# Placement of the conformer convolution units among the projections, and of the first two loads of their inputs

A Trainium2 kernel in raw Bass, reviewed for correctness before it was run.

## The reference

~~~python
import math
import jax, jax.numpy as jnp
from jax import lax
import numpy as np
D_MODEL = 1024
BATCH = 1
SEQ = 2048
DEPTH = 1
CTX_LEN = 256
GRID_W = 64
W_LRU = D_MODEL // 2
W_POOL = D_MODEL // 4
W_CONF = D_MODEL // 4
W_MIX = W_LRU + W_POOL + W_CONF
LRU_HEADS = 8
LRU_HD = W_LRU // LRU_HEADS
LRU_CONV = 4
LRU_C = 8.0
POOL_WINDOWS = (2, 4, 8, 16)
POOL_GROUPS = len(POOL_WINDOWS)
POOL_GD = W_POOL // POOL_GROUPS
CONF_K = 31
IN_WIDTHS = (W_LRU, W_LRU, W_POOL, W_POOL, W_CONF, W_CONF, W_CONF)
N_IN = sum(IN_WIDTHS)
IN_SPLITS = tuple(int(v) for v in np.cumsum(IN_WIDTHS)[:-1])
EPS = 1e-6
LN_EPS = 1e-5
kernel_name = "hybrid_lru_pool_conformer_dit"
def rmsnorm(x, g):
    x32 = x.astype(jnp.float32)
    y = x32 * lax.rsqrt(jnp.mean(x32 * x32, axis=-1, keepdims=True) + EPS)
    return (y * g.astype(jnp.float32)).astype(x.dtype)
def pos_embed_2d(n):
    ROWS = n // GRID_W
    row = jnp.repeat(jnp.arange(ROWS, dtype=jnp.float32), GRID_W)
    col = jnp.tile(jnp.arange(GRID_W, dtype=jnp.float32), ROWS)
    q = D_MODEL // 4
    omega = 1.0 / (10000.0 ** (jnp.arange(q, dtype=jnp.float32) / q))
    def enc(p):
        ang = p[:, None] * omega[None, :]
        return jnp.concatenate([jnp.sin(ang), jnp.cos(ang)], axis=-1)
    return jnp.concatenate([enc(row), enc(col)], axis=-1)
def modulation(cond, w_mod, b_mod):
    m = jnp.dot(jax.nn.silu(cond), w_mod) + b_mod
    return jnp.split(m, 3, axis=-1)
def dwconv(x, w, b, pad_l, pad_r):
    C = x.shape[-1]
    y = lax.conv_general_dilated(
        x, w[:, None, :].astype(x.dtype), window_strides=(1,), padding=[(pad_l, pad_r)],
        dimension_numbers=('NWC', 'WIO', 'NWC'), feature_group_count=C)
    return y + b
def lru_coeffs(xc, wa, ba, wx, bx, lam):
    B_, N, _ = xc.shape
    xh = xc.reshape(B_, N, LRU_HEADS, LRU_HD)
    r = jax.nn.sigmoid(jnp.einsum('bnhi,hij->bnhj', xh, wa).reshape(B_, N, W_LRU) + ba)
    i = jax.nn.sigmoid(jnp.einsum('bnhi,hij->bnhj', xh, wx).reshape(B_, N, W_LRU) + bx)
    log_a = (-LRU_C * r.astype(jnp.float32)) * jax.nn.softplus(-lam.astype(jnp.float32))
    a = jnp.exp(log_a)
    mult = jnp.sqrt(-jnp.expm1(2.0 * log_a))
    b = mult * (i * xc).astype(jnp.float32)
    return a, b
def _combine(left, right):
    a_l, b_l = left
    a_r, b_r = right
    return a_l * a_r, a_r * b_l + b_r
def linear_scan(a, b, h0, reverse):
    if h0 is not None:
        idx = -1 if reverse else 0
        b = b.at[:, idx].add(a[:, idx] * h0)
    _, h = lax.associative_scan(_combine, (a, b), reverse=reverse, axis=1)
    return h
def lru_branch(vx, vc, conv_w, conv_b, wa, ba, wx, bx, lam):
    pl = LRU_CONV // 2
    pr = LRU_CONV - 1 - pl
    xc = dwconv(vx, conv_w, conv_b, pl, pr)
    cc = dwconv(vc, conv_w, conv_b, pl, pr)
    y_x = jnp.zeros(vx.shape, jnp.float32)
    y_c = jnp.zeros(vc.shape, jnp.float32)
    for d, rev in enumerate((False, True)):
        a_c, b_c = lru_coeffs(cc, wa[d], ba[d], wx[d], bx[d], lam[d])
        h_c = linear_scan(a_c, b_c, None, rev)
        h0 = h_c[:, 0] if rev else h_c[:, -1]
        a_x, b_x = lru_coeffs(xc, wa[d], ba[d], wx[d], bx[d], lam[d])
        h_x = linear_scan(a_x, b_x, h0, rev)
        y_x = y_x + h_x
        y_c = y_c + h_c
    return y_x.astype(vx.dtype), y_c.astype(vc.dtype)
def pool_mixer(v, pool_w, pool_scale):
    B_, N, _ = v.shape
    v32 = v.astype(jnp.float32)
    cs = jnp.concatenate([jnp.zeros((B_, 1, W_POOL), jnp.float32), jnp.cumsum(v32, axis=1)], axis=1)
    t = jnp.arange(N)
    outs = []
    for gi, w in enumerate(POOL_WINDOWS):
        lo = jnp.clip(t - w // 2, 0, N)
        hi = jnp.clip(t + w // 2, 0, N)
        sl = cs[..., gi * POOL_GD:(gi + 1) * POOL_GD]
        mean = (jnp.take(sl, hi, axis=1) - jnp.take(sl, lo, axis=1)) / (hi - lo).astype(jnp.float32)[:, None]
        outs.append(mean - v32[..., gi * POOL_GD:(gi + 1) * POOL_GD])
    d = jnp.stack(outs, axis=2).astype(v.dtype)
    y = jnp.einsum('bngi,gij->bngj', d, pool_w).reshape(B_, N, W_POOL)
    return y * pool_scale
def conformer_conv(v, gg, dw, dw_b, ln_g, ln_b, pw):
    z = v * jax.nn.sigmoid(gg)
    z = dwconv(z, dw, dw_b, CONF_K // 2, CONF_K // 2)
    z32 = z.astype(jnp.float32)
    mu = jnp.mean(z32, axis=-1, keepdims=True)
    var = jnp.mean(jnp.square(z32 - mu), axis=-1, keepdims=True)
    z = ((z32 - mu) * lax.rsqrt(var + LN_EPS) * ln_g.astype(jnp.float32) + ln_b.astype(jnp.float32)).astype(v.dtype)
    z = jax.nn.silu(z)
    return jnp.einsum('bnc,ce->bne', z, pw)
def merge_out(y_lru, g_lru, y_pool, g_pool, y_conf, g_conf, w_out):
    z = jnp.concatenate([y_lru * jax.nn.silu(g_lru), y_pool * jax.nn.silu(g_pool),
                         y_conf * jax.nn.silu(g_conf)], axis=-1)
    return jnp.einsum('bnm,md->bnd', z, w_out)
def setup_inputs(seed: int = 0) -> dict:
    key = jax.random.key(seed)
    ks = jax.random.split(key, 24)
    f32 = jnp.float32
    def nrm(k, shape, s):
        return jax.random.normal(k, shape, f32) * s
    L = DEPTH
    x = nrm(ks[0], (BATCH, SEQ, D_MODEL), 1.0)
    c = nrm(ks[1], (BATCH, D_MODEL), 1.0)
    ctx = nrm(ks[2], (BATCH, CTX_LEN, D_MODEL), 1.0)
    c_ctx = nrm(ks[3], (D_MODEL,), 1.0)
    w_mod = nrm(ks[4], (L, D_MODEL, 3 * D_MODEL), 0.5 * D_MODEL ** -0.5)
    b_mod = nrm(ks[5], (L, 3 * D_MODEL), 0.02)
    g_pre = 1.0 + nrm(ks[6], (L, D_MODEL), 0.05)
    w_in = nrm(ks[7], (L, D_MODEL, N_IN), D_MODEL ** -0.5)
    lru_conv_w = nrm(ks[8], (L, LRU_CONV, W_LRU), LRU_CONV ** -0.5)
    lru_conv_b = nrm(ks[9], (L, W_LRU), 0.02)
    lru_wa = nrm(ks[10], (L, 2, LRU_HEADS, LRU_HD, LRU_HD), LRU_HD ** -0.5)
    lru_ba = nrm(ks[11], (L, 2, W_LRU), 0.02)
    lru_wx = nrm(ks[12], (L, 2, LRU_HEADS, LRU_HD, LRU_HD), LRU_HD ** -0.5)
    lru_bx = nrm(ks[13], (L, 2, W_LRU), 0.02)
    a_pow = jax.random.uniform(ks[14], (L, 2, W_LRU), f32, 0.9, 0.999)
    s = a_pow ** (1.0 / LRU_C)
    lru_lambda = jnp.log(s) - jnp.log1p(-s)
    pool_w = nrm(ks[15], (L, POOL_GROUPS, POOL_GD, POOL_GD), POOL_GD ** -0.5)
    pool_scale = 1.0 + nrm(ks[16], (L, W_POOL), 0.1)
    conf_dw = nrm(ks[17], (L, CONF_K, W_CONF), CONF_K ** -0.5)
    conf_dw_b = nrm(ks[18], (L, W_CONF), 0.02)
    conf_ln_g = 1.0 + nrm(ks[19], (L, W_CONF), 0.05)
    conf_ln_b = nrm(ks[20], (L, W_CONF), 0.02)
    conf_pw = nrm(ks[21], (L, W_CONF, W_CONF), W_CONF ** -0.5)
    w_out = nrm(ks[22], (L, W_MIX, D_MODEL), W_MIX ** -0.5)
    g_post = 1.0 + nrm(ks[23], (L, D_MODEL), 0.05)
    return {"x": x, "c": c, "ctx": ctx, "c_ctx": c_ctx, "w_mod": w_mod, "b_mod": b_mod,
            "g_pre": g_pre, "w_in": w_in, "lru_conv_w": lru_conv_w, "lru_conv_b": lru_conv_b,
            "lru_wa": lru_wa, "lru_ba": lru_ba, "lru_wx": lru_wx, "lru_bx": lru_bx,
            "lru_lambda": lru_lambda, "pool_w": pool_w, "pool_scale": pool_scale,
            "conf_dw": conf_dw, "conf_dw_b": conf_dw_b, "conf_ln_g": conf_ln_g, "conf_ln_b": conf_ln_b,
            "conf_pw": conf_pw, "w_out": w_out, "g_post": g_post}
def reference(x, c, ctx, c_ctx, w_mod, b_mod, g_pre, w_in, lru_conv_w, lru_conv_b, lru_wa, lru_ba,
              lru_wx, lru_bx, lru_lambda, pool_w, pool_scale, conf_dw, conf_dw_b, conf_ln_g, conf_ln_b,
              conf_pw, w_out, g_post):
    n = x.shape[1]
    x = x + pos_embed_2d(n).astype(x.dtype)[None]
    for l in range(DEPTH):
        need_ctx = l < DEPTH - 1
        sh_x, sc_x, gt_x = modulation(c, w_mod[l], b_mod[l])
        sh_c, sc_c, gt_c = modulation(c_ctx, w_mod[l], b_mod[l])
        hx = rmsnorm(x, g_pre[l]) * (1 + sc_x[:, None, :]) + sh_x[:, None, :]
        hc = rmsnorm(ctx, g_pre[l]) * (1 + sc_c) + sh_c
        ux = jnp.einsum('bnd,de->bne', hx, w_in[l])
        vx_lru, gx_lru, vx_pool, gx_pool, vx_conf, ggx_conf, gx_conf = jnp.split(ux, IN_SPLITS, axis=-1)
        if need_ctx:
            uc = jnp.einsum('bnd,de->bne', hc, w_in[l])
            vc_lru, gc_lru, vc_pool, gc_pool, vc_conf, ggc_conf, gc_conf = jnp.split(uc, IN_SPLITS, axis=-1)
        else:
            vc_lru = jnp.einsum('bnd,de->bne', hc, w_in[l][:, :W_LRU])
        y_lru_x, y_lru_c = lru_branch(vx_lru, vc_lru, lru_conv_w[l], lru_conv_b[l], lru_wa[l], lru_ba[l],
                                      lru_wx[l], lru_bx[l], lru_lambda[l])
        y_pool_x = pool_mixer(vx_pool, pool_w[l], pool_scale[l])
        y_conf_x = conformer_conv(vx_conf, ggx_conf, conf_dw[l], conf_dw_b[l], conf_ln_g[l], conf_ln_b[l], conf_pw[l])
        o_x = merge_out(y_lru_x, gx_lru, y_pool_x, gx_pool, y_conf_x, gx_conf, w_out[l])
        if need_ctx:
            y_pool_c = pool_mixer(vc_pool, pool_w[l], pool_scale[l])
            y_conf_c = conformer_conv(vc_conf, ggc_conf, conf_dw[l], conf_dw_b[l], conf_ln_g[l], conf_ln_b[l], conf_pw[l])
            o_c = merge_out(y_lru_c, gc_lru, y_pool_c, gc_pool, y_conf_c, gc_conf, w_out[l])
            ctx = ctx + gt_c * rmsnorm(o_c, g_post[l])
        x = x + gt_x[:, None, :] * rmsnorm(o_x, g_post[l])
    return x
_drawn_inputs = setup_inputs
def setup_inputs(seed=0):
    import zlib
    import numpy as np
    out = dict(_drawn_inputs(seed))
    spreads = {}
    factors = {'ctx': 35.646,
     'c_ctx': 3.617,
     'b_mod': 2.855,
     'g_pre': 3.268,
     'lru_conv_b': 15.57,
     'lru_wa': 2.756,
     'lru_ba': 200.0,
     'lru_bx': 37.963,
     'pool_scale': 8.0,
     'conf_dw': 3.083,
     'conf_dw_b': 48.609,
     'conf_ln_g': 24.066,
     'conf_ln_b': 57.371,
     'conf_pw': 2.944,
     'g_post': 5.179}
    for name, (base, spread) in spreads.items():
        noise = np.random.default_rng([zlib.crc32(name.encode()), seed]).standard_normal(out[name].shape)
        drawn = base * np.exp(spread * noise) if base else spread * noise
        out[name] = __import__('jax').numpy.asarray(drawn.astype(out[name].dtype))
    for name, factor in factors.items():
        out[name] = (out[name] * factor).astype(out[name].dtype)
    return out
~~~

## The kernel before

This version deadlocked:

~~~text
DeadlockException: Deadlock detected!
simulate(): machine quiescent with 44 timeline(s) still parked — deadlock:
  core 0 I-1044: parked on SemWait { wait: SyncWait { sync_type: semaphore, id: 165, ant_name: Some("conf_glu"), wait_mode: sem_ge_imm, wait_value: Some(1), wait_reg: None }, receive_overhead_ns: 35 }
  core 0 I-1046: parked on DeviceAcquire { device: Engine { engine: Pool, component: WAIT_STAGE }, role: OTHER, parts: DeviceParts { mask: 65535, mode: 0 } }
  core 0 I-1049: parked on DeviceAcquire { device: Engine { engine: Pool, component: WAIT_STAGE }, role: OTHER, parts: DeviceParts { mask: 65535, mode: 0 } }
  core 0 I-2103: parked on SemWait { wait: SyncWait { sync_type: semaphore, id: 168, ant_name: Some("conf_in0"), wait_mode: sem_ge_imm, wait_value: Some(32), wait_reg: None }, receive_overhead_ns: 8 }
  core 0 I-2105: parked on DeviceAcquire { device: Engine { engine: Activation, component: WAIT_STAGE }, role: OTHER, parts: DeviceParts { mask: 65535, mode: 0 } }
  core 0 I-216: parked on SemWait { wait: SyncWait { sync_type: semaphore, id: 141, ant_name: Some("unit_evacuated"), wait_mode: sem_ge_imm, wait_value: Some(20), wait_reg: None }, receive_overhead_ns: 0 }
  core 0 I-3416: parked on SemWait { wait: SyncWait { sync_type: semaphore, id: 164, ant_name: Some("conf_sigmoid"), wait_mode: sem_ge_imm, wait_value: Some(1), wait_reg: None }, receive_overhead_ns: 7 }
[cut]
~~~

Parts that the change does not touch are left out, as marked.

~~~python
import concourse.bass as bass
from concourse import mybir
from contextlib import ExitStack
P = 128
D = 1024
SEQ = 2048
CTX = 256
KD = D // P
CH = 512
NCH = SEQ // CH
TPC = CH // P
NT_IN = 18
V_LRU, G_LRU, V_POOL, G_POOL, V_CONF, GG_CONF, G_CONF = 0, 4, 8, 10, 12, 14, 16
N_LRU = 4
CONF_K = 31
HALO = CONF_K // 2
PHASES = 8
NPH = SEQ // PHASES
GROUP_CH = P // PHASES
N_CONV = 256 // GROUP_CH
REACH = (HALO + PHASES - 1) // PHASES
SHIFTS = 2 * REACH + 1
PH = 8
EPS = 1e-6
LN_EPS = 1e-5
PAR = {}
_n = 0
for _name, _w in (("c", 16), ("b_mod", 16), ("g_pre", 8), ("lru_ba", 8), ("lru_bx", 8), ("lam", 8),
                  ("conv_w", 16), ("conv_b", 4), ("pool_scale", 2), ("conf_dw_b", N_CONV),
                  ("ln_g", 2), ("ln_b", 2), ("pool_edge", 32)):
    PAR[_name] = _n
    _n += _w
N_PAR = _n
ORDER = [0, 1, 12, 14, 13, 15, 2, 3, 8, 9, 4, 5, 6, 7, 10, 11, 16, 17]
PROJECTIONS = [(o, c) for c in range(NCH) for o in (0, 1)] + [(o, c) for o in range(2, NT_IN) for c in range(NCH)]
N_CU = N_LRU
CONV_FROM = 18
def unit_list():
    units, convs = [], 0
    for n, (o, c) in enumerate(PROJECTIONS):
        units.append((o, c))
        if n >= CONV_FROM and (n - CONV_FROM) % 2 == 0 and convs < N_CONV:
            units.append(("conv", convs))
            convs += 1
    return units
UNITS = unit_list()
CONV_AT = [UNITS.index(("conv", g)) for g in range(N_CONV)]
PROJ_AT = [UNITS.index(u) for u in PROJECTIONS]
CONV_TILES = (V_CONF, V_CONF + 1, GG_CONF, GG_CONF + 1)
def unit_of(tile, chunk):
    return N_CU + UNITS.index((ORDER.index(tile), chunk))
STEPS = N_LRU * (NCH + 1)
PIECES = ["ctx", 1, 0, NCH - 1, 2]
LAST_PIECE = [0, 3, 4, 4, 4]
LAST_USE = [0, 3, NCH, NCH, 3]
GATES_AFTER = [PROJ_AT[8 + 23 * q // 10] for q in range(STEPS)]
STEP_END = GATES_AFTER[1:] + [GATES_AFTER[-1] + 1]
def convs_in_step(q, lead):
    return [g for g in range(N_CONV) if GATES_AFTER[q] <= CONV_AT[g] - lead < STEP_END[q]]
SIDE_BEHIND = ("mu", "pmm", "pw", "pool")
SIDE_PIECES = 2
def splits_before(q):
    t, s = divmod(q, NCH + 1)
    return (2 * NCH + 1) * t + (2 * s - 1 if s else 0)
def mixer_kernel(nc, x, ctx, par, w_mod, b_gate, g_post, w_in, gate_w, pool_w, conv_dw, conf_pw, w_out,
                 pos_row, pos_col, u_dram, uc_dram, cv_dram, y_dram, out):
    f32 = mybir.dt.float32
    f32r = mybir.dt.float32r
    ACT = mybir.ActivationFunctionType
    ALU = mybir.AluOpType
    es = ExitStack()
    with es:
        base = (nc.sbuf_base + 31) // 32 * 32
        end = nc.sbuf_usable_end
        def at(name, shape, off, dt=f32):
            return nc.alloc_sbuf_tensor_at(name, shape, dt, offset=off)
        class Area:
            def __init__(self, off, limit):
                self.off, self.limit = off, limit
            def take(self, name, shape, dt=f32):
                t = at(name, shape, self.off, dt)
                n = 4
                for v in shape[1:]:
                    n *= v
                self.off += (n + 31) // 32 * 32
                assert self.off <= self.limit, (name, self.off, self.limit)
                return t
        fixed = Area(base, end)
        x0 = fixed.off
        xTh = fixed.take("xTh", [P, KD, SEQ], f32r)
        xTl = fixed.take("xTl", [P, KD, SEQ], f32r)
        w0 = fixed.off
        wh = fixed.take("wh", [P, 2, KD, P], f32r)
        wl = fixed.take("wl", [P, 2, KD, P], f32r)
        ustage = fixed.take("ustage", [P, 2, CH])
        prm = fixed.take("prm", [P, N_PAR])
        sml = fixed.take("sml", [P, 128])
        r0 = fixed.off
        wm = at("wm", [P, 8, KD, 256], x0)
        xg = at("xg", [P, KD, SEQ], x0 + 4 * KD * SEQ)
        wraw = at("wraw", [P, 2, KD, P], w0 + 4 * 2 * KD * P)
        c3 = (NCH - 1) * CH
        a2 = Area(r0, end)
        cbuf = a2.take("cbuf", [P, CTX // P, KD, P])
        hcl = a2.take("hcl", [P, KD, CTX], f32r)
        ewraw = at("ewraw", [P, 2, KD, P], a2.off)
        ewl = a2.take("ewl", [P, 2, KD, P], f32r)
        posr = a2.take("posr", [P, TPC, CH])
        posc = a2.take("posc", [P, CH])
        fbuf = a2.take("fbuf", [P, 4, CH])
        ident = a2.take("ident", [P, P])
        mrow = a2.take("mrow", [2, 2 * D])
        a3 = Area(r0, end)
        xc = a3.take("xc", [P, CTX + SEQ])
        yrow = a3.take("yrow", [P, SEQ])
        vbuf = a3.take("vbuf", [P, 2, 3 + CH])
        sph = a3.take("sph", [P, 2, CH], f32r)
        spl = a3.take("spl", [P, 2, CH], f32r)
        Ib = a3.take("Ib", [P, 2, CH])
        Ab = a3.take("Ab", [P, 2, CH])
        Qb = a3.take("Qb", [P, 2, CH])
        gwh = a3.take("gwh", [P, 4, P], f32r)
        gwl = a3.take("gwl", [P, 4, P], f32r)
        gwr = a3.take("gwr", [P, 4, 64])
        cwh = a3.take("cvwh", [P, SHIFTS, P], f32r)
        cwraw = at("cvwraw", [P, SHIFTS, P], a3.off)
        cwl = a3.take("cvwl", [P, SHIFTS, P], f32r)
        cg = at("cvg", [P, 2, NPH + 2 * REACH], a3.off)
        czh = a3.take("cvzh", [P, 2, NPH + 2 * REACH], f32r)
        cz = at("cvz", [P, 2, NPH + 2 * REACH], a3.off)
        czl = a3.take("cvzl", [P, 2, NPH + 2 * REACH], f32r)
        a4 = Area(r0, end)
        la = a4.take("la", [P, 2, CH])
        lq = a4.take("lq", [P, 2, CH])
        lr = a4.take("lr", [P, 2, 2, CH])
        lsh = a4.take("lsh", [P, 2, CH], f32r)
        lsl = a4.take("lsl", [P, 2, CH], f32r)
        ly = a4.take("ly", [P, 2, CH])
        lsd = a4.take("lsd", [P, CH])
        pyo = a4.take("pyo", [P, CH])
        pv = a4.take("pv", [P, CH + 2 * PH])
        pa = a4.take("pa", [P, CH + 2 * PH])
        pb = a4.take("pb", [P, CH + 2 * PH])
        pdh = a4.take("pdh", [P, CH], f32r)
        pdl = a4.take("pdl", [P, CH], f32r)
        py = a4.take("py", [P, CH])
        pwr = a4.take("pwr", [P, 2, P])
        pwh = a4.take("pwh", [P, 2, P], f32r)
        pwl = a4.take("pwl", [P, 2, P], f32r)
        pcwr = a4.take("pcwr", [P, 4, P])
        pcwh = a4.take("pcwh", [P, 4, P], f32r)
        pcwl = a4.take("pcwl", [P, 4, P], f32r)
        onesk = a4.take("onesk", [P, P])
        crep = a4.take("crep", [P, KD, P])
        a5 = Area(x0, w0)
        woh = a5.take("woh", [P, KD, D], f32r)
        wol = a5.take("wol", [P, KD, D], f32r)
        z1 = a5.off
        zh = a5.take("zh", [P, 2, KD, CH], f32r)
        zl = a5.take("zl", [P, 2, KD, CH], f32r)
        zsize = 4 * KD * CH
        wg = [at("wg0", [P, KD, CH], z1 + zsize), at("wg1", [P, KD, CH], z1 + 3 * zsize)]
        ab = Area(w0, r0)
        wor = ab.take("wor", [P, 2, D])
        yb = ab.take("yb", [P, 3, CH])
        gb = ab.take("gb", [P, 3, CH])
        a6 = Area(r0, end)
        xres = a6.take("xres", [P, 2, D])
        tout = a6.take("tout", [P, 2, D])
        sqj = a6.take("sqj", [P, D])
        gbc = a6.take("gbc", [P, D])
        gpo = a6.take("gpo", [P, D])
        posr2 = a6.take("posr2", [P, 2, CH])
        posc2 = a6.take("posc2", [P, CH])
        def col(i, n=1):
            return sml[:, i:i + n]
        cs = col(0, 16)
        mo = 16
        kn, kp, k2 = col(48, 8), col(56, 8), col(64, 8)
        epsc, lnepsc = col(72), col(73)
        sq2 = col(74, 8)
        ssq = col(82, 4)
        rst = col(86, 8)
        carry = col(94, 2)
        lt = col(96, 32)
        ss2, ssum, rs2, rr2 = lt[:, 0:2], lt[:, 2:3], lt[:, 3:4], lt[:, 4:5]
        def par_col(name, i=0, n=1):
            return prm[:, PAR[name] + i:PAR[name] + i + n]
        bank = [es.enter_context(nc.psum_tensor(f"bank{i}", [P, CH], f32)) for i in range(8)]
        pu = bank[0:2]
        gr = [bank[2:4], bank[6:8]]
        gi_ = bank[4:6]
        tp = bank[4:8]
        junk = bank[2:4]
        lmu, lvar, lpo, pmb = bank[2], bank[3], bank[4:6], bank[6:8]
        ob = [bank[2:4], bank[4:6], bank[6:8]]
        gob = bank[0:2]
        def sem(name):
            return es.enter_context(nc.semaphore(name))
        s_par, s_id, s_posc = sem("params_in"), sem("ident_ready"), sem("poscol_in")
        s_wm = [sem(f"wmod_in{m}") for m in range(8)]
        s_mrow, s_modT = sem("mod_rows"), sem("mod_turned")
        s_cs, s_mod, s_sc, s_kl = sem("silu_c"), sem("mod_psum"), sem("scales_ready"), sem("lru_consts")
        s_xin = [sem(f"x_in{g}") for g in range(NCH + 1)]
        s_pr, s_pad, s_pcd = sem("posrow_in"), sem("posrow_added"), sem("poscol_added")
        s_sqh, s_ssum, s_el = sem("squares_half"), sem("square_sums"), sem("exp_lam")
        s_oss = sem("out_square_sum")
        s_sq, s_sd, s_xh = sem("squares"), sem("rms_root"), sem("xhat_ready")
        s_tp, s_f, s_hh, s_hl = sem("transposed"), sem("modulated"), sem("hT_hi"), sem("hT_lo")
        s_wr, s_whi, s_wlo = [sem(f"w_raw_in{b}") for b in range(2)], sem("w_hi"), sem("w_lo")
        s_pu, s_ev = sem("unit_done"), sem("unit_evacuated")
        s_us = [sem(f"u_stored{b}") for b in range(2)]
        s_gz, s_gw, s_gwh, s_gwl = sem("gatew_zeroed"), sem("gatew_in"), sem("gatew_hi"), sem("gatew_lo")
        s_v, s_cv = [sem(f"v_in{b}") for b in range(2)], sem("convolved")
        s_sh, s_sl, s_pg, s_sig = sem("split_hi"), sem("split_lo"), sem("gates_done"), sem("sigmoids")
        s_aq, s_exp, s_m2, s_rt = sem("a_and_q"), sem("tanhs"), sem("one_minus_a2"), sem("roots")
        s_ix, s_st, s_ya, s_ys = sem("gated_input"), sem("scan_done"), sem("y_added"), sem("y_stored")
        s_czero, s_cgs, s_cz = sem("conf_zeroed"), sem("conf_sigmoid"), sem("conf_glu")
        s_czh, s_czl = sem("conf_z_hi"), sem("conf_z_lo")
        s_cl = [sem(f"conf_in{b}") for b in range(2)]
        s_cwr, s_cwhi, s_cwlo = sem("convw_in"), sem("convw_hi"), sem("convw_lo")
        s_dve = sem("dve_chain")
        s_pool = sem("pool_chain")
        s_tw, s_twz, s_twh, s_twl = sem("tailw_in"), sem("tailw_zero"), sem("tailw_hi"), sem("tailw_lo")
        s_la, s_mu, s_zc, s_lsq, s_var = sem("ln_in"), sem("ln_mean"), sem("ln_centred"), sem("ln_squares"), sem("ln_var")
        s_lsd, s_lzn, s_lsi, s_lhi, s_llo = sem("ln_root"), sem("ln_normed"), sem("ln_silu"), sem("ln_hi"), sem("ln_lo")
        s_lpw, s_lye, s_lys = sem("conf_product"), sem("conf_y"), sem("conf_y_stored")
        s_pa = sem("pair_sums")
        s_pvi, s_psm, s_pd, s_pdh, s_pdl = sem("pool_in"), sem("pool_sums"), sem("pool_diff"), sem("pool_hi"), sem("pool_lo")
        s_pmm, s_pye, s_pys = sem("pool_product"), sem("pool_y"), sem("pool_y_stored")
        s_wor, s_woh, s_wol = [sem(f"wo_in{b}") for b in range(2)], sem("wo_hi"), sem("wo_lo")
        s_cr, s_gmm, s_gbc, s_gpo = sem("c_repeated"), sem("gate_product"), sem("gate_row"), sem("gpost_in")
        s_wg = [sem(f"wgate_in{h}") for h in range(2)]
        s_yg = [sem(f"yg_in{b}") for b in range(3)]
        s_sg, s_z, s_zh, s_zl = sem("gate_silu"), sem("z_ready"), sem("z_hi"), sem("z_lo")
        s_om, s_osq, s_ort, s_ot = sem("out_product"), sem("out_squares"), sem("out_root"), sem("out_scaled")
        s_xr = [sem(f"xres_in{b}") for b in range(2)]
        s_xp, s_of = sem("xres_pos"), sem("out_final")
        s_out = [sem(f"out_stored{b}") for b in range(2)]
        s_p2c = sem("poscol2_in")
        block = es.enter_context(nc.Block())
        GROUPS = [("ctx", CTX // P)] + [(c, TPC) for c in range(NCH)]
        def tiles_before(g):
            return 0 if g == 0 else CTX // P + TPC * (g - 1)
        def group_cols(g):
            return (c3, c3 + CTX) if g == 0 else ((g - 1) * CH, g * CH)
        def rows(g, i, k0, k1):
            if g == 0:
                return cbuf[:, i, k0:k1, :]
            a = (g - 1) * CH + i * P
            return xg[:, k0:k1, a:a + P]
        def phases(ap, n):
            return ap.rearrange("p (j n) -> p j n", n=n)
        def by_phase(ap):
            return ap.rearrange("p (n j) -> p j n", j=PHASES)
        def low_place(g, k):
            return hcl[:, k, :] if g == 0 else xTl[:, k, (g - 1) * CH:g * CH]
        def slices(ap):
            return ap.rearrange("p (k j) -> p k j", j=P)
        def early_w(t):
            if t < 2:
                return wh[:, t], wl[:, t]
            a = c3 + CTX + (t - 2) * P
            return xTh[:, :, a:a + P], ewl[:, t - 2]
        W_JOBS = [(t, early_w(t)) for t in range(4)] + [(ORDER[o], (wh[:, o % 2], wl[:, o % 2])) for o in range(2, NT_IN)]
        def w_raw(w):
            return ewraw[:, w - 2] if w in (2, 3) else wraw[:, w % 2]
        LAST_OF = [max(n for n, (oo, c) in enumerate(UNITS) if oo == o) for o in range(NT_IN)]
        def w_slot_free(w):
            if w < 4:
                return 0
            return N_CU + LAST_OF[w - 4] + 1
        def w_job_of(o):
            return o if o < 2 else o + 2
        def step_chunks(s):
            return (None, None) if s == 0 else (s - 1, NCH - s)
        def xc_piece(c):
            return xc[:, 0:CTX] if c is None or c == "ctx" else xc[:, CTX + c * CH:CTX + (c + 1) * CH]
        LN_JOBS = list(range(NCH))
        POOL_JOBS = [(i, c) for c in range(NCH) for i in (0, 1)]
        rest = [("unit", n) for n in range(GATES_AFTER[-1] + 1, len(UNITS))]
        TAIL, rest = rest[:-6], rest[-6:]
        side = [("gate", 0)] + [(kind, k) for k in range(KD) for kind in ("wo", "item")]
        side[9:9], side[14:14] = [("gmm", 0)], [("gmm", 1)]
        for c in range(NCH + 1):
            now, before = c < NCH, c > 0
            steps = [("mu", c) if now else None, ("swish", c - 1) if before else None,
                     ("pmm", 2 * c - 1) if before else None, rest.pop(0) if rest and now else None,
                     ("pool", 2 * c) if now else None,
                     rest.pop(0) if rest and now else None, ("var", c) if now else None, ("pw", c - 1) if before else None,
                     ("pool", 2 * c + 1) if now else None, ("pmm", 2 * c) if now else None,
                     rest.pop(0) if rest and now else None]
            for token in [token for token in steps if token]:
                TAIL.append(token)
                if ("unit", len(UNITS) - 1) in TAIL and token[0] in SIDE_BEHIND:
                    TAIL += side[:SIDE_PIECES]
                    side = side[SIDE_PIECES:]
        TAIL += side
        assert not rest
        ITEMS = [(c, k) for c in range(NCH) for k in range(KD)]
        TILES = [(c, i) for c in range(NCH) for i in range(TPC)]
        STAGE5 = []
        for n, (c, i) in enumerate(TILES):
            STAGE5.append(("tile", n))
            if c + 1 < NCH:
                STAGE5 += [("item", (c + 1) * KD + m) for m in range(3 * i, min(3 * i + 3, KD))]
        @block.sync
        def _(sp):
            sp.dma_start(prm[:], par).then_inc(s_par, 16)
            def load_rows(g):
                src = ctx if g == 0 else x[(g - 1) * CH:g * CH, :]
                for i in range(GROUPS[g][1]):
                    sp.dma_start(rows(g, i, 0, KD), src[i * P:(i + 1) * P, :].rearrange("p (k j) -> p k j", j=P)).then_inc(s_xin[g], 16)
            def load_pos(g):
                if g >= 2:
                    sp.wait_ge(s_pad, TPC * (g - 1))
                sp.dma_start(posr[:], pos_row[g - 1]).then_inc(s_pr, 16)
            def load_w(w):
                if w >= 2:
                    sp.wait_ge(s_wlo, w - 1)
                if w_slot_free(w):
                    sp.wait_ge(s_pu, w_slot_free(w))
                sp.dma_start(w_raw(w), w_in[W_JOBS[w][0]]).then_inc(s_wr[w % 2], 16)
            def store_out(n):
                sp.wait_ge(s_of, n + 1)
                sp.dma_start(out[n * P:(n + 1) * P, :], tout[:, n % 2, :]).then_inc(s_out[n % 2], 16)
            for m in range(8):
                sp.dma_start(wm[:, m], w_mod[m]).then_inc(s_wm[m], 16)
                if m == 0:
                    load_w(0)
                if m == 1:
                    load_rows(0)
                if m == 3:
                    load_w(1)
                if m == 5:
                    load_rows(1)
                    load_pos(1)
                    sp.dma_start(posc[:], pos_col).then_inc(s_posc, 16)
            load_w(2)
            load_rows(2)
            load_pos(2)
            load_rows(3)
            load_w(3)
            load_rows(4)
            load_pos(3)
            def store_u(U):
                sp.wait_ge(s_ev, U + 1)
                o, c = UNITS[U - N_CU] if U >= N_CU else (None, None)
                if U < N_CU:
                    dst, src = uc_dram[U], ustage[:, U % 2, 0:CTX]
                elif o == "conv":
                    dst, src = cv_dram[c], ustage[:, U % 2, 0:NPH]
                elif ORDER[o] in CONV_TILES:
                    dst = phases(u_dram[ORDER[o]], NPH)[:, :, c * CH // PHASES:(c + 1) * CH // PHASES]
                    src = phases(ustage[:, U % 2, :], CH // PHASES)
                else:
                    dst, src = u_dram[ORDER[o], :, c * CH:(c + 1) * CH], ustage[:, U % 2, :]
                sp.dma_start(dst, src).then_inc(s_us[U % 2], 16)
            def load_conv_w(j):
                if j:
                    sp.wait_ge(s_pu, N_CU + CONV_AT[j - 1] + 1)
                sp.dma_start(cwraw[:], conv_dw[j]).then_inc(s_cwr, 16)
            def load_conv_z(j):
                if j < 2:
                    sp.wait_ge(s_czero, 2)
                else:
                    sp.wait_ge(s_pu, N_CU + CONV_AT[j - 2] + 1)
                half, rows_ = divmod(j, P // GROUP_CH)
                for tile, dst in ((V_CONF + half, cz), (GG_CONF + half, cg)):
                    for c in range(NCH):
                        U = unit_of(tile, c)
                        sp.wait_ge(s_us[U % 2], 16 * (U // 2 + 1))
                    src = u_dram[tile, rows_ * GROUP_CH:(rows_ + 1) * GROUP_CH, :].rearrange("c (j n) -> (c j) n", n=NPH)
                    sp.dma_start(dst[:, j % 2, REACH:REACH + NPH], src).then_inc(s_cl[j % 2], 16)
            def after_unit(n):
                for o in range(2, NT_IN):
                    if n == LAST_OF[o - 2]:
                        load_w(o + 2)
                for j in range(N_CONV):
                    if n == (CONV_AT[j - 2] if j >= 2 else CONV_AT[0] - 3 + j):
                        load_conv_z(j)
                    if n == (CONV_AT[j - 1] if j else CONV_AT[0] - 3):
                        load_conv_w(j)
            for U in range(N_CU):
                store_u(U)
            for n in range(GATES_AFTER[-1] + 1):
                if n == 0:
                    load_pos(4)
                store_u(N_CU + n)
                after_unit(n)
            def load_item(n):
                c, k = ITEMS[n]
                if n >= 3:
                    sp.wait_ge(s_zl, n - 2)
                if c == 0 and k == 4:
                    sp.wait_ge(s_pys, 32)
                if c == 0 and k == 6:
                    sp.wait_ge(s_lys, 32)
                sp.dma_start(yb[:, n % 3, :], y_dram[k, :, c * CH:(c + 1) * CH]).then_inc(s_yg[n % 3], 16)
                gt = (G_LRU + k) if k < 4 else (G_POOL + k - 4) if k < 6 else (G_CONF + k - 6)
                sp.dma_start(gb[:, n % 3, :], u_dram[gt, :, c * CH:(c + 1) * CH]).then_inc(s_yg[n % 3], 16)
            def load_wg(h):
                for m in range(2):
                    sp.dma_start(wg[h][:, :, m * 256:(m + 1) * 256], w_mod[8 + 2 * h + m]).then_inc(s_wg[h], 16)
            def load_wo(k):
                if k >= 2:
                    sp.wait_ge(s_wol, k - 1)
                sp.dma_start(wor[:, k % 2, :], w_out[k * P:(k + 1) * P, :]).then_inc(s_wor[k % 2], 16)
            for kind, n in TAIL:
                if kind == "gate":
                    sp.wait_ge(s_pu, N_CU + len(UNITS))
                    sp.wait_ge(s_wlo, len(W_JOBS))
                    sp.wait_ge(s_ys, 64 * N_LRU)
                    for b in range(2):
                        sp.wait_ge(s_us[b], 16 * (N_CU + len(UNITS)) // 2)
                    load_wo(0)
                    load_item(0)
                    load_wo(1)
                    load_item(1)
                    load_item(2)
                    load_wg(0)
                if kind == "wo" and n + 2 < KD:
                    load_wo(n + 2)
                if kind == "item" and n + 3 < KD:
                    load_item(n + 3)
                if kind == "item" and n == 0:
                    load_wg(1)
                if kind == "unit":
                    store_u(N_CU + n)
                    after_unit(n)
                if kind == "pmm":
                    i, c = POOL_JOBS[n]
                    sp.wait_ge(s_pye, n + 1)
                    sp.dma_start(y_dram[4 + i, :, c * CH:(c + 1) * CH], pyo[:]).then_inc(s_pys, 16)
                if kind == "pw":
                    sp.wait_ge(s_lye, 2 * n + 2)
                    for i in range(2):
                        sp.dma_start(y_dram[6 + i, :, n * CH:(n + 1) * CH], ly[:, i, :]).then_inc(s_lys, 16)
            sp.wait_ge(s_lye, 2 * NCH)
            sp.wait_ge(s_lys, 32 * NCH)
            sp.wait_ge(s_pys, 32 * NCH)
            sp.dma_start(gbc[:], b_gate.partition_broadcast(P)).then_inc(s_gpo, 16)
            sp.dma_start(gpo[:], g_post.partition_broadcast(P)).then_inc(s_gpo, 16)
            sp.dma_start(posc2[:], pos_col).then_inc(s_p2c, 16)
            for kind, n in STAGE5:
                if kind == "item":
                    load_item(n)
                else:
                    if n >= 2:
                        sp.wait_ge(s_of, n - 1)
                    sp.dma_start(xres[:, n % 2, :], x[n * P:(n + 1) * P, :]).then_inc(s_xr[n % 2], 16)
                    sp.dma_start(posr2[:, n % 2, :], pos_row[n // TPC, :, n % TPC, :]).then_inc(s_xr[n % 2], 16)
                    if n >= 1:
                        store_out(n - 1)
            store_out(len(TILES) - 1)
            for b in range(2):
                sp.wait_ge(s_out[b], 16 * len(TILES) // 2)
        @block.gpsimd
        def _(pool):
            g = nc.gpsimd
            def round_hi(dst, src):
                return g.tensor_scalar(dst, src, 1.0, 1.0, ALU.mult, ALU.mult)
            g.memset(ident[:], 0.0).then_inc(s_id, 1)
            pool.wait_ge(s_id, 1)
            g.affine_select(out=ident[:], in_=ident[:], compare_op=ALU.not_equal, fill=1.0, base=0,
                            pattern=[[-1, P]], channel_multiplier=1).then_inc(s_id, 1)
            def add_rows(gi):
                pool.wait_ge(s_xin[gi], 16 * TPC)
                pool.wait_ge(s_pr, 16 * gi)
                for i in range(TPC):
                    r = rows(gi, i, 0, KD // 2)
                    g.tensor_tensor(out=r, in0=r, in1=slices(posr[:, i, :]), op=ALU.add).then_inc(s_pad, 1)
            def hi_group(gi, ks=range(KD)):
                a, b = group_cols(gi)
                for k in ks:
                    idx = 8 * gi + k
                    pool.wait_ge(s_f, idx + 1)
                    if gi == NCH and k == 0:
                        pool.wait_ge(s_pu, N_CU)
                    round_hi(xTh[:, k, a:b], fbuf[:, idx % 4, 0:b - a]).then_inc(s_hh, 1)
            first, second = range(0, KD // 2), range(KD // 2, KD)
            add_rows(1)
            hi_group(0)
            hi_group(1, first)
            add_rows(2)
            hi_group(1, second)
            add_rows(3)
            for gi in range(2, NCH + 1):
                hi_group(gi, first)
                if gi + 2 <= NCH:
                    add_rows(gi + 2)
                hi_group(gi, second)
            pool.wait_ge(s_hl, 8 * (NCH + 1))
            g.memset(gwh[:].bitcast(f32), 0.0).then_inc(s_gz, 1)
            g.memset(gwl[:].bitcast(f32), 0.0).then_inc(s_gz, 1)
            g.memset(cz[:], 0.0).then_inc(s_czero, 1)
            g.memset(cg[:], 0.0).then_inc(s_czero, 1)
            def load_gate_w(t):
                if t:
                    pool.wait_ge(s_gwl, 2 * t)
                g.dma_start(gwr[:], gate_w[t]).then_inc(s_gw, 16)
            def load_v(p):
                t, j = divmod(p, NCH + 1)
                if p >= 2:
                    pool.wait_ge(s_cv, p - 1)
                c = PIECES[j]
                if c == "ctx":
                    pool.wait_ge(s_us[t % 2], 16 * (t // 2 + 1))
                    g.dma_start(vbuf[:, p % 2, 2:2 + CTX], uc_dram[t]).then_inc(s_v[p % 2], 16)
                else:
                    a, b = max(c * CH - 2, 0), min((c + 1) * CH + 1, SEQ)
                    U = unit_of(V_LRU + t, NCH - 1)
                    for back in (0, 1):
                        pool.wait_ge(s_us[(U - back) % 2], 16 * ((U - back) // 2 + 1))
                    off = a - (c * CH - 2)
                    g.dma_start(vbuf[:, p % 2, off:off + b - a], u_dram[V_LRU + t, :, a:b]).then_inc(s_v[p % 2], 16)
            def gate_w_hi(t):
                pool.wait_ge(s_gw, 16 * (t + 1))
                if t:
                    pool.wait_ge(s_pg, (NCH + 1) * t)
                else:
                    pool.wait_ge(s_gz, 2)
                for i, h in enumerate((slice(0, 64), slice(64, 128))):
                    round_hi(gwh[h, :, h], gwr[h]).then_inc(s_gwh, 1)
                    pool.wait_ge(s_gwh, 2 * t + i + 1)
            def split(q):
                t, s = divmod(q, NCH + 1)
                pool.wait_ge(s_cv, (NCH + 1) * t + LAST_PIECE[s] + 1)
                if q:
                    pool.wait_ge(s_pg, q)
                n = CTX if s == 0 else CH
                pieces = step_chunks(s)[0:1] if s == 0 else step_chunks(s)
                for d, c in enumerate(pieces):
                    round_hi(sph[:, d, 0:n], xc_piece(c)).then_inc(s_sh, 1)
                for d, c in enumerate(pieces):
                    pool.wait_ge(s_sh, splits_before(q) + d + 1)
                    g.tensor_tensor(out=spl[:, d, 0:n], in0=xc_piece(c), in1=sph[:, d, 0:n].bitcast(f32),
                                    op=ALU.subtract).then_inc(s_sl, 1)
            def gated_input(q):
                s = q % (NCH + 1)
                f, b = step_chunks(s)
                n = CTX if s == 0 else CH
                for d, c in enumerate((f, b)):
                    pool.wait_ge(s_sig, 4 * q + d + 3)
                    I = Ib[:, d, 0:n]
                    g.tensor_tensor(out=I, in0=I, in1=xc_piece(c), op=ALU.mult).then_inc(s_ix, 1)
            def add_y(q):
                t, s = divmod(q, NCH + 1)
                if s < 3:
                    return
                for d, c in enumerate(step_chunks(s)):
                    pool.wait_ge(s_st, 2 * q + d + 1)
                    yc = yrow[:, c * CH:(c + 1) * CH]
                    g.tensor_tensor(out=yc, in0=yc, in1=Qb[:, d, :], op=ALU.add).then_inc(s_ya, 1)
                pool.wait_ge(s_ya, 4 * t + 2 * (s - 3) + 2)
                for c in step_chunks(s):
                    g.dma_start(y_dram[t, :, c * CH:(c + 1) * CH], yrow[:, c * CH:(c + 1) * CH]).then_inc(s_ys, 16)
            def conv_z_hi(j):
                pool.wait_ge(s_cz, j + 1)
                mid = slice(REACH, REACH + NPH)
                round_hi(czh[:, j % 2, mid], cz[:, j % 2, mid]).then_inc(s_czh, 1)
            def conv_w_lo(j):
                pool.wait_ge(s_cwhi, j + 1)
                g.tensor_tensor(out=cwl[:], in0=cwraw[:], in1=cwh[:].bitcast(f32), op=ALU.subtract).then_inc(s_cwlo, 1)
            def w_lo(w):
                pool.wait_ge(s_whi, w + 1)
                h, l = W_JOBS[w][1]
                g.tensor_tensor(out=l, in0=w_raw(w), in1=h.bitcast(f32), op=ALU.subtract).then_inc(s_wlo, 1)
            load_gate_w(0)
            load_v(0)
# ... lines 571 to 605 left out
            pool.wait_ge(s_ys, 64 * N_LRU)
            pool.wait_ge(s_pu, N_CU + CONV_AT[-1] + 1)
            g.memset(pwr[:], 0.0).then_inc(s_twz, 1)
            g.memset(onesk[:], 1.0 / 256.0).then_inc(s_twz, 1)
# ... lines 610 to 617 left out
            def load_pool(n):
# ... lines 619 to 621 left out
                U = unit_of(V_POOL + i, NCH - 1)
# ... lines 623 to 631 left out
            def load_ln(n):
                if n:
                    pool.wait_ge(s_zc, 2 * n)
                else:
                    for U in range(N_CU + CONV_AT[-1] - 1, N_CU + CONV_AT[-1] + 1):
                        pool.wait_ge(s_us[U % 2], 16 * (U // 2 + 1))
                part = slice(n * CH // PHASES, (n + 1) * CH // PHASES)
# ... lines 639 to 700 left out
        def _(act):
# ... lines 702 to 714 left out
            def squares(gi):
                for i in range(GROUPS[gi][1]):
                    T = tiles_before(gi) + i
# ... lines 718 to 796 left out
            def conv_w_hi(j):
                act.wait_ge(s_cwr, 16 * (j + 1))
                if j:
                    act.wait_ge(s_pu, N_CU + CONV_AT[j - 1] + 1)
                a.activation(cwh[:], cwraw[:], ACT.Copy).then_inc(s_cwhi, 1)
            first, second = range(0, KD // 2), range(KD // 2, KD)
# ... lines 803 to 832 left out
            def unit_side(n):
# ... lines 834 to 836 left out
                for j in range(N_CONV):
                    if n == CONV_AT[j] - 4:
                        conv_sigmoid(j)
                    if n == CONV_AT[j] - 1:
                        conv_w_hi(j)
                evac(N_CU + n)
# ... lines 843 to 929 left out
        def _(dve):
# ... lines 931 to 1049 left out
            def scans(q):
                t, s = divmod(q, NCH + 1)
                n = CTX if s == 0 else CH
                for d, c in enumerate(step_chunks(s)):
                    dve.wait_ge(s_rt, 2 * q + d + 1)
                    dve.wait_ge(s_ix, 2 * q + d + 1)
                    I = Ib[:, d, 0:n]
# ... lines 1057 to 1063 left out
                    A, B, O = Ab[:, d, 0:n], I, o
                    if d:
                        A, B, O = A[:, ::-1], B[:, ::-1], o[:, ::-1]
# ... lines 1067 to 1208 left out
        def _(pe):
# ... lines 1210 to 1246 left out
            def unit(n):
                o, c = UNITS[n]
                if o == "conv":
                    U = N_CU + n
# ... lines 1251 to 1392 left out
def kernel(**inputs):
# ... lines 1394 to 1423 left out
    for name, v in arrays.items():
        v = np.ascontiguousarray(v)
        feed[f"in_{name}"] = v
        args.append(nc.dram_tensor(f"in_{name}", v.shape, mb.dt.from_np(v.dtype), kind="ExternalInput").ap())
    for name, shape in (("u", (NT_IN, P, SEQ)), ("uc", (N_LRU, P, CTX)), ("cv", (N_CONV, P, NPH)), ("y", (KD, P, SEQ))):
        args.append(nc.dram_tensor(f"scratch_{name}", shape, f32, kind="Internal").ap())
    args.append(nc.dram_tensor("out_0", (SEQ, D), f32, kind="ExternalOutput").ap())
# ... lines 1431 to 1434 left out
~~~

## The change

The conformer convolutions run as 16 extra matmul units interleaved with the 72 input projections. Each needs its value and gate rows back from DRAM, a sigmoid on ScalarE, a product, and a high/low split before the matmul. The change starts the convolutions two projections later and issues the first two input loads further ahead of the first convolution. The rows are then in flight before ScalarE reaches the first sigmoid, and the run no longer stops there.

~~~diff
--- before.py
+++ after.py
@@ -33,9 +33,9 @@
 N_PAR = _n
 ORDER = [0, 1, 12, 14, 13, 15, 2, 3, 8, 9, 4, 5, 6, 7, 10, 11, 16, 17]
 PROJECTIONS = [(o, c) for c in range(NCH) for o in (0, 1)] + [(o, c) for o in range(2, NT_IN) for c in range(NCH)]
 N_CU = N_LRU
-CONV_FROM = 18
+CONV_FROM = 20
 def unit_list():
     units, convs = [], 0
     for n, (o, c) in enumerate(PROJECTIONS):
         units.append((o, c))
@@ -376,9 +376,9 @@
                 for o in range(2, NT_IN):
                     if n == LAST_OF[o - 2]:
                         load_w(o + 2)
                 for j in range(N_CONV):
-                    if n == (CONV_AT[j - 2] if j >= 2 else CONV_AT[0] - 3 + j):
+                    if n == (CONV_AT[j - 2] if j >= 2 else CONV_AT[0] - 6 + j):
                         load_conv_z(j)
                     if n == (CONV_AT[j - 1] if j else CONV_AT[0] - 3):
                         load_conv_w(j)
             for U in range(N_CU):
~~~

## The check

The check is the build for the chip, then a run in the instruction-level simulator with its race detector on. The run must end, and the outputs must be finite and agree with the reference within bounds. The ways it can end:

A. it passes
B. a data race: two accesses to the same memory (SBUF, PSUM or DRAM) that nothing orders, a PSUM bank conflict among them
C. a semaphore race: a wait that different increments can meet, or an increment or clear that is not ordered with a wait and can change what the wait sees
D. deadlock or hang: instructions wait on each other for ever, whether the build finds the cycle, the simulator stops, or the run times out
E. NaN or inf turns up in an output or on the way
F. wrong values: finite, but they differ from the reference by more than the check allows
G. a read of memory that was never written or still holds another tile's data, or an access out of bounds
H. the build refuses the kernel: no space, an operand or instruction that the hardware rules do not allow, or a check of the builder such as low-precision accumulation
I. the chip stops the program with an error

## The review, before the run

**The earlier stop.** With `CONV_FROM = 18`, `CONV_AT[0]` is 19. ScalarE runs `conv_sigmoid(0)` at `n == CONV_AT[j] - 4`, which is unit 15, ahead of `evac(N_CU + n)` in the same call. Sync issued `load_conv_z(0)` only after storing unit 16. It was parked in `store_u(19)` on `unit_evacuated >= 20`, which is the evacuation of unit 15. That is the cycle in the report: `conf_in0 >= 32`, `conf_sigmoid >= 1` and `conf_glu >= 1` all hang from it.

**New numbers.** Projection 20 keeps index 20, so convolution g sits at 21 + 3g, from 21 to 66.
- `load_conv_z(0)` follows the store of unit 15, and `conv_sigmoid(0)` is at unit 17. Sync needs `s_ev >= 20`, and ScalarE evacuates units 15 and 16 before it blocks.
- `load_conv_z(1)` follows the store of unit 16, and its sigmoid is at unit 20.
- For j >= 2 the load is at `CONV_AT[j-2]` and the sigmoid two units later, as before.

**Data present at the earlier load.** Convolutions 0 and 1 read tiles 12 and 14, which are units 8 to 15. The last is `unit_of(14, 3)` = 19, stored immediately before `after_unit(15)`. The waits come to 160 on both `s_us` semaphores, so the DRAM rows have landed. An offset of one more would have asked for a store not yet issued; this one is exact. Convolution 8 needs tiles 13 and 15, finished at unit 25, and loads at unit 39.

**What stands before the load on Sync.** At unit 15, `load_w(7)` waits for `s_wlo >= 6` and `s_pu >= 20`. Both concern units up to 15, which PE can finish without the convolution.

**Buffers.** The first two loads use slots 0 and 1 of `cz` and `cg`, after `s_czero >= 2`. Later loads wait on `s_pu` of convolution j-2. Each `s_cl` slot gets two DMAs, 32 per load. The DMA page of the Trainium skill says only the full increment proves the data landed, and the reported wait is for 32. A slot's next load cannot overlap its previous use.

**Weights.** `load_conv_w(0)` is at unit 18 and `conv_w_hi(0)` at unit 20. Later ones load at `CONV_AT[j-1]` and round two units after. `cwraw` shares bytes with `cwl`, and the `s_pu` wait covers that.

**Step assignment.** `GATES_AFTER` runs 8, 10, 12, 14, 17, 19, 22, up to 64, 67. For gate positions from projection 21 to projection 49, spacing relative to the convolutions is unchanged; only the convolution number shifts by one. `CONV_AT[15]` = 66 lies below `STEP_END[-1]` = 68, so `convs_in_step` drops none at the upper end for a non-negative lead. `GATES_AFTER[-1]` stays 67, so the Sync main loop and `TAIL` have the same length.

**Tail.** GpSimd reuses the scan area after `s_ys >= 256` and `s_pu >= N_CU + CONV_AT[-1] + 1` = 71. `load_ln` waits on units 69 and 70, one of each store parity. Both follow `CONV_AT`. The staging pair still totals 92 stores, 736 per semaphore.

**Numerics and space.** No shape, dtype, operand or arithmetic changes. PSUM use is the same alternation of `pu`.

**Least trusted place.** The GpSimd and VectorE step bodies that call `convs_in_step` are left out. GpSimd now waits at `conv_z_hi(0)` until ScalarE passes unit 16. That unit needs `w_lo(6)` from GpSimd, so `w_lo(6)` must come first in GpSimd's order. Its raw weights load after unit 11 and unit 16 needs them, so a placement by unit index would put it well ahead.

For a lead of up to 4, ScalarE needs no later gate step before the sigmoid. The next gate position is then at least `CONV_AT - 3`. A second deadlock there is the main risk. The earlier run also stopped before much of the schedule had been exercised.

A 0.66, B 0.06, C 0.04, D 0.17, E 0.01, F 0.03, G 0.02, H 0.01, I 0.00.

Forecast: A

## The result

The version read memory that it had not written, or went out of bounds.

~~~text
RuntimeError: Attempt to read data for sbuf tensor cvzh_83 (id: 40) accessed memory that's potentially conflicting with
  - cvg_82 (line 76, 
~~~

## The repair

A later version passed the same check. Against the failing version:

~~~diff
--- before.py
+++ after.py
@@ -487,20 +487,20 @@
             add_rows(3)
             for gi in range(2, NCH + 1):
                 hi_group(gi, first)
                 if gi + 2 <= NCH:
                     add_rows(gi + 2)
                 hi_group(gi, second)
             pool.wait_ge(s_hl, 8 * (NCH + 1))
             g.memset(gwh[:].bitcast(f32), 0.0).then_inc(s_gz, 1)
             g.memset(gwl[:].bitcast(f32), 0.0).then_inc(s_gz, 1)
-            g.memset(cz[:], 0.0).then_inc(s_czero, 1)
-            g.memset(cg[:], 0.0).then_inc(s_czero, 1)
+            g.memset(czl[:].bitcast(f32), 0.0).then_inc(s_czero, 1)
+            g.memset(czh[:].bitcast(f32), 0.0).then_inc(s_czero, 1)
             def load_gate_w(t):
                 if t:
                     pool.wait_ge(s_gwl, 2 * t)
                 g.dma_start(gwr[:], gate_w[t]).then_inc(s_gw, 16)
             def load_v(p):
                 t, j = divmod(p, NCH + 1)
                 if p >= 2:
                     pool.wait_ge(s_cv, p - 1)
                 c = PIECES[j]
~~~

## Why

**The shared bytes.** `cg = at("cvg", [P, 2, NPH + 2 * REACH], a3.off)` is placed at the offset that the next line, `czh = a3.take("cvzh", ...)`, then takes. Both have the same shape and 4-byte elements, so they cover the same bytes exactly. `cz` and `czl` pair up in the same way.

**The padding.** HALO is 15 and PHASES is 8, so REACH is 2. A row has 256 + 4 = 260 columns per slot, and SHIFTS is 5. Five shifted windows of 256 columns span all 260, so the convolution needs the two columns at each end. They must be zero.

**Who wrote them.** The zeros came from `g.memset(cz[:], 0.0)` and `g.memset(cg[:], 0.0)`, so in the `cg`/`czh` bytes they were recorded under `cvg`. Afterwards `conv_z_hi` writes `czh` only over `mid = slice(REACH, REACH + NPH)`, columns 2 to 257. The loads also touch only `REACH:REACH + NPH`. In the lines shown, columns 0, 1, 258 and 259 of both slots are therefore never written through `czh`.

**The message.** When a read through `czh` reaches those columns, the simulator finds bytes last written through another tensor. It says `cvzh_83` "accessed memory that's potentially conflicting with" `cvg_82`. The text is cut there and names no instruction. The convolution matmul is the reader that the layout implies.

**Relation to the change.** The memsets are untouched by it. In the version before, the run parked on `conf_in0`, `conf_sigmoid` and `conf_glu`, before any convolution could read its input. The change cleared that stop: the first load now follows unit 15 and the first sigmoid comes at unit 17. By count both edits were needed (neither alone was run):
- With only `CONV_FROM = 20`, the load would sit at 21 - 3 = 18, behind the sigmoid at 17.
- With only the offset of 6, the load would sit at 19 - 6 = 13. It would wait for stores of units up to 15, which Sync had not yet issued.

**The repair.** It zeroes the same two areas through `czl[:].bitcast(f32)` and `czh[:].bitcast(f32)`. The padding now belongs to the tensors that are read. The loads and the product then reuse only the middle columns, which `czh` and `czl` take back by writing them. The bytes, the zeros, the order of the two areas (`cz`/`czl` first, then `cg`/`czh`) and the two `s_czero` increments are as before. The repair puts the ownership right and changes no computed value. The `czh` line answers the printed message. The `czl` line removes the same pattern in `cz`/`czl`, which the cut message does not show failing. The bitcast follows the form already used for `gwh` and `gwl`.

**Not settled.** The evidence does not say which instruction raised the error, whether `czl` would have raised its own, or whether the bitcast is required. The later version passed the same check and differs only in these two lines, which fixes the cause to the memsets.

## On a chip

Very probably only the checker objects: both versions put zeros in the same bytes, and the same chain of waits from `s_czero` orders them before the reads. This rests on the shared offsets in the code and on the SBUF page of the Trainium skill, which describes an operand as a start address with steps and counts and gives it no owner; no chip run is shown.

## The review in hindsight

The review was right that the old deadlock was gone, and its counts for the loads hold. It missed the fault in **Buffers**: "The first two loads use slots 0 and 1 of `cz` and `cg`, after `s_czero >= 2`." It treated the memset as an ordering matter and never asked which tensor name the padding was written under, or who reads the padding.

It did see one alias, "`cwraw` shares bytes with `cwl`, and the `s_pu` wait covers that." It did not set the `cg`/`czh` and `cz`/`czl` pairs beside it, though `conv_z_hi` rewrites only part of `czh`.

The printed lines were enough to suspect the fault, though the matmul that reads the padding is left out. They show the two `at(..., a3.off)` placements, the memsets through `cz` and `cg`, `mid` in `conv_z_hi`, and SHIFTS of 5 over 260 columns. The two memsets just above already zeroed `gwh` and `gwl` through the names that later hold the weights.

It also wrote that "The earlier run also stopped before much of the schedule had been exercised", yet gave G only 0.02 and did not examine what the convolution would read first.

## What to carry to other kernels

Where two tensors share bytes, list for each reader every column it touches and the name under which that column was last written. Padding set once and skipped by the later partial writes is one such gap; zero it through the tensor that will be read. When a change clears a deadlock, review the first instructions that now run, not only the lines that moved, because the earlier run proved nothing about them.
